# A change to a kernel

A Trainium2 kernel in raw Bass. Each change is traced through the code before it is run; then its result is given, and at the end why.

## The inputs

From the reference program:

~~~python
D_MODEL = 1024
BATCH = 1
SEQ = 256
DEPTH = 1
EPS = 1e-6
HG_HEADS = 8
HG_KDIM = 128
HG_VDIM = 128
HG_CHUNK = 64
HG_WIDTH_K = HG_HEADS * HG_KDIM
HG_WIDTH_V = HG_HEADS * HG_VDIM
MLA_HEADS = 8
MLA_Q_RANK = 384
MLA_KV_RANK = 256
MLA_NOPE = 128
MLA_ROPE = 64
MLA_VDIM = 128
MLA_QK_DIM = MLA_NOPE + MLA_ROPE
ROPE_THETA = 10000.0
Q_BLOCK = 128
N_BRANCH = 2
IN_SPLITS = (HG_WIDTH_K, HG_WIDTH_K, HG_WIDTH_V, HG_WIDTH_V, MLA_Q_RANK, MLA_KV_RANK, MLA_ROPE, D_MODEL, D_MODEL)
IN_COLS = sum(IN_SPLITS)
N_GROUPS = 8
EXPERTS_PER_GROUP = 8
N_EXPERTS = N_GROUPS * EXPERTS_PER_GROUP
TOP_K_IN_GROUP = 2
EXPERT_FF = 512
MOE_BLOCK = 128
HEAD_DIM = 64
MOBA_HEADS = 8
MOBA_BLOCK = 256
MOBA_TOPK = 3
MOBA_Q_CHUNK = 8
DSA_HEADS = 8
DSA_TOPK = 256
DSA_Q_CHUNK = 16
IDX_HEADS = 8
IDX_DIM = 64
MEM_LEN = 256
X_HEADS = 4
X_HEAD_DIM = 128
RMS_EPS = 1e-6
N_BRANCH_2 = 3
MOBA_W = MOBA_HEADS * HEAD_DIM
DSA_W = DSA_HEADS * HEAD_DIM
X_W = X_HEADS * X_HEAD_DIM
NEG_INF = -jnp.inf
def setup_inputs(seed=0):
    out = dict(first_inputs(seed))
    for name, value in second_inputs(seed + 1).items():
        if name != "x":
            out[name + "_2"] = value
    return out
def setup_inputs(seed=0):
    import zlib
    import numpy as np
    out = dict(_drawn_inputs(seed))
    spreads = {}
    factors = {'hg_out_norm_w': 3.606,
     'mla_q_norm_w': 8.0,
     'mla_kv_norm_w': 6.854,
     'router_group_b': 3.869,
     'router_expert_b': 8.0,
     'g_in_2': 5.936,
     'b_merge_2': 8.0,
     'g_mem_2': 8.0}
    for name, (base, spread) in spreads.items():
        noise = np.random.default_rng([zlib.crc32(name.encode()), seed]).standard_normal(out[name].shape)
        drawn = base * np.exp(spread * noise) if base else spread * noise
        out[name] = __import__('jax').numpy.asarray(drawn.astype(out[name].dtype))
    for name, factor in factors.items():
        out[name] = (out[name] * factor).astype(out[name].dtype)
    return out
~~~

## The kernel

This version passes the check below. Parts that the changes do not touch are left out, as marked.

~~~python
from contextlib import ExitStack
import numpy as np
import concourse.bass as bass
from concourse import mybir
F32 = mybir.dt.float32
F32R = mybir.dt.float32r
I32 = mybir.dt.int32
U32 = mybir.dt.uint32
ALU = mybir.AluOpType
ACT = mybir.ActivationFunctionType
AX = mybir.AxisListType
P = 128
S = 256
NT = S // P
D = 1024
KC = D // P
EPS = 1e-6
NEG = -1e30
USED = -3e38
SLOTS = 4
SLOT = 4096
HH = 8
XH = 4
HG_SCALE = 128 ** -0.5
MLA_Q, MLA_KV, MLA_ROPE = 384, 256, 64
MLA_SCALE = 192 ** -0.5
NG, NE_G, FF = 8, 8, 512
NEXP = NG * NE_G
CAP = 32
EG = 4
GROUPS = NEXP // EG
SEL = 128
TOPK = 64
LEVELS = [1, 2, 4, 8, 16, 32, 64]
C_ID, C_EPS, C_CAUS, C_LEV = 0, 128, 136, 264
C_TRI = C_LEV + 128 * (len(LEVELS) + 1)
C_ONE, C_IOTA, C_IOTA8, C_INVF, C_COS, C_SIN, C_REV8 = (C_TRI + x for x in (128, 256, 288, 296, 328, 392, 456))
NCONST = C_REV8 + 8
# ... lines 39 to 48 left out
        pair = (row // (2 * b) == col // (2 * b)) & (row % (2 * b) < b) & (col % (2 * b) >= b)
# ... lines 50 to 77 left out
def units_2():
    kv = [("xv", "w_mem_kv_2", 512, 512, 8)]
    u = [("iq", 4096), ("ikw", 4608), ("dq", 2048), ("dv", 3072), ("dk", 2560), ("mv", 1024), ("mq", 0),
         ("dg", 3584), ("mk", 512), ("mg", 1536)]
    u = kv + [(n, "w_in_2", c, 72 if n == "ikw" else 512, 8) for n, c in u]
    u += [("xq", "w_in_2", 4680, 512, 8), ("xg", "w_in_2", 5192, 512, 8)]
    u += [(f"gl{i}", "w_in_2", 5704 + 512 * i, 512, 8) for i in range(6)]
    u += [("um", "w_up_moba_2", 0, 1024, 4), ("ud", "w_up_dsa_2", 0, 1024, 4), ("ux", "w_up_cross_2", 0, 1024, 4)]
    u += [(f"w2{i}", "w_out_2", 512 * i, 512, 8) for i in range(2)]
    return u
UNITS_1, UNITS_2 = units_1(), units_2()
UNIT_XK = ("xk", "w_mem_kv_2", 0, 512, 8)
CAUSAL = [(0, 0, 8, 1), (1, 0, 4, 2), (1, 4, 4, 2)]
CROSS = [(0, 0, 4, 2), (1, 0, 4, 2)]
CHUNKS = [("mla", c) for c in CAUSAL] + [("dsa", c) for c in CAUSAL] + [("moba", c) for c in CAUSAL] + \
         [("cross", c) for c in CROSS]
def slots(kind, nh):
    return list(range(nh)) if kind == "cross" else [*range(0, nh, 2), *range(1, nh, 2)]
def index_at(i, nk):
    return i % 2, (i // 2) * nk
def plan():
    p = []
    def proj(*names):
        p.extend(("proj", n, "P") for n in names)
    def soft(g):
        p.extend([("scores", g, "A"), ("soft", g, "")])
    def turn(g, following, *names, then=()):
        p.append(("normal", g, ""))
        if following is not None:
            soft(following)
        p.append(("probsT", g, "B"))
        p.extend((x, n, "") for x, n in then)
        proj(*names)
        p.append(("pv", g, "B"))
# ... lines 112 to 147 left out
    p.append(("xT", 1, "A"))
    p.append(("xT", 2, "B"))
    proj("rt")
    p.append(("head", ("xk", 20), ""))
    p.append(("rank", 0, "A"))
    proj("xk")
    p.append(("moe", 0, ""))
    p.append(("stats", "mid", ""))
    proj("xv")
# ... lines 157 to 188 left out
PLAN = plan()
USE, FULL_AT = {}, {}
def count_uses():
    n = dict.fromkeys(("P0", "P1", "A", "B"), 0)
    turn = 0
    for name, arg, regions in PLAN:
        use = {}
        for r in regions:
            if r == "P":
                r, turn = f"P{turn}", 1 - turn
            n[r] += 1
            use[r] = n[r]
        USE[name, arg] = use
count_uses()
SEQ = {g: n for n, g in enumerate(arg for name, arg, _ in PLAN if name == "scores")}
AT = {n: g for g, n in SEQ.items()}
STEP_UNIT = {f"uq{i}{c}": f"uq{i}" for i in range(2) for c in "np"}
STEP_UNIT |= {n: "ukv" for n in ("kn0", "kn1", "vm0", "vm1")}
STEP_UNIT |= {f"u{c}{i}": f"u{c}" for c in "mdx" for i in range(2)}
LAST = {"uq0": "uq0p", "uq1": "uq1p", "ukv": "vm1", "um": "um1", "ud": "ud1", "ux": "ux1"}
CHUNKS_G = [("w1", 0), ("w1", 1), ("w3", 0), ("w3", 1), ("w2", 0), ("w2", 1)]
NC_G = len(CHUNKS_G)
PAIRS = GROUPS // 2
def build(nc, ins, out):
    with ExitStack() as ctx:
        def sb(name, shape, dt=F32):
            return ctx.enter_context(nc.sbuf_tensor(name, shape, dt))
        def sem(name):
            return ctx.enter_context(nc.semaphore(name))
        ring = sb("ring", [P, SLOTS, SLOT])
        X = sb("X", [P, NT, D])
        consts = sb("consts_sb", [P, NCONST])
        arena = sb("arena", [P, 14 * 2048])
        small = sb("small", [P, 512])
        columns = sb("columns_sb", [P, 200])
        vec, rbias = columns[:, 0:128], columns[:, 128:200]
        rope1 = sb("rope1", [P, 4, 64])
        rtw = sb("rtw", [P, KC, 72])[:, :, :]
        idx8 = sb("idx8", [P, 8], U32)
        ints = sb("ints", [P, 4], I32)
        def area(a, *shape, off=0):
            n = int(np.prod(shape))
            ap = arena[:, a * 2048 + off:a * 2048 + off + n]
            if len(shape) == 1:
                return ap
            names = "abcd"[:len(shape)]
            kw = {names[i]: shape[i] for i in range(len(shape))}
            return ap.rearrange(f"p ({' '.join(names)}) -> p {' '.join(names)}", **kw)
# ... lines 237 to 240 left out
        GA, GB, GH = area(9, KC, S), area(10, KC, S), area(11, NT, D)
        C = area(13, NT, 704)
# ... lines 243 to 254 left out
        xs = [area(10, KC, SEL, off=1024 * i) for i in range(2)]
        gs, hid, hidT = area(11, FF), area(11, FF, off=512), area(11, 4, P, off=1024)
        selTs = area(11, S, off=1536)
        ysb = area(13, D)
        selA = area(12, NT, EG, CAP, off=1088)
        selW = area(12, NT, EG, CAP, off=1344)
        L = area(12, NT, 72)
        lrow = area(12, NT, 8, off=256)
        PAD = NEXP + EG
        M, W, pos = area(12, NT, NEXP, off=512), area(12, NT, PAD, off=640), area(12, NT, PAD, off=776)
        memT = area(1, KC, S)
        wxk = area(10, KC, 512)
        mem = area(13, NT, D)
        xm, xo = area(0, NT, D), area(5, NT, D)
        qkT = {"iq": area(2, 4, S), "dq": area(2, 4, S, off=1024), "dk": area(3, 4, S),
# ... lines 270 to 275 left out
        xqT, xkT, xv = area(8, 4, S), area(13, 4, S, off=1024), area(9, NT, 512)
# ... lines 277 to 284 left out
        ps = {"P0": ctx.enter_context(nc.psum_tensor("psP0", [P, 1024], F32)),
              "P1": ctx.enter_context(nc.psum_tensor("psP1", [P, 1024], F32)),
              "A": ctx.enter_context(nc.psum_tensor("psA", [P, 1024], F32)),
              "B": ctx.enter_context(nc.psum_tensor("psB", [P, 1024], F32))}
        ident = consts[:, C_ID:C_ID + P]
# ... lines 290 to 311 left out
        rounds_ready = sem("rounds_ready")
        chunk_in = [sem(f"chunk_in_{i}") for i in range(4)]
        used = sem("used")
        rt_in, xk_in = sem("rt_in"), sem("xk_in")
        rt_scaled, wo_half, ffn_sums, tokens_ready = sem("rt_scaled"), sem("wo_half"), sem("ffn_sums"), sem("tokens_ready")
        sel_ready, pos_step = sem("sel_ready"), sem("pos_step")
        selW_ready, selT_full, selT_copied = sem("selW_ready"), sem("selT_full"), sem("selT_copied")
        gathered, xs_ready = sem("gathered"), sem("xs_ready")
        gate_read, hid_ready, turned, hidT_ready = sem("gate_read"), sem("hid_ready"), sem("turned"), sem("hidT_ready")
        no_rows = sem("no_rows")
        y_copied, scattered, added = sem("y_copied"), sem("scattered"), sem("added")
        o_summed, index_added = sem("o_summed"), sem("index_added")
        stream_scaled = sem("stream_scaled")
        ONE_UP = {"act": (gate_read, selT_copied, y_copied), "dve": (hid_ready, pos_step)}
        def one_up(e, name):
            for s in ONE_UP[name]:
                e.sem_inc(s, 1)
        stored = sem("stored")
        block = ctx.enter_context(nc.Block())
        def wait_full(e, key, region=None):
            for r, n in USE[key].items():
                if region in (None, r):
                    e.wait_ge(full[r], n)
        def wait_empty(e, key, region=None):
            for r, n in USE[key].items():
                if region in (None, r):
                    e.wait_ge(empty[r], n)
        def region_of(key):
            return list(USE[key])[0]
        def may_fill(e, key, region=None):
            for r, n in USE[key].items():
                if region in (None, r) and n > 1:
                    e.wait_ge(empty[r], n - 1)
        def bc(ap, shape, axis):
            return ap.unsqueeze(axis).broadcast_to(shape)
        unit_at = {}
        for lands, units in ((landed, UNITS_1), (landed2, UNITS_2)):
            for n, u in enumerate(units):
                unit_at[u[0]] = (n % SLOTS, lands[n % SLOTS], 16 * (n // SLOTS + 1), u)
        def unit_ap(name):
            if name == "xk":
                return wxk
            slot, _, _, (_, _, _, cols, kc) = unit_at[name]
            return ring[:, slot, 0:kc * cols].rearrange("p (k n) -> p k n", k=kc)
        def wait_unit(e, name):
            if name == "xk":
                e.wait_ge(xk_in, 16)
                return
            e.wait_ge(unit_at[name][1], unit_at[name][2])
        def chunk_stats(g):
            base = 64 + 24 * (SEQ[g] % 2)
            return [small[:, base + 8 * i:base + 8 * i + CHUNKS[g][1][2]] for i in range(3)]
        def chunk_of(c):
            return held[c % 4], chunk_in[c % 4]
        SCATTER = [(0, 0, 0), (0, 1, 512), (1, 0, 0), (1, 1, 512)]
        def moe_tensor(pe):
            zG, zU = ps["P0"][:, 0:512], ps["P0"][:, 512:1024]
            zY, zA, zH, zS = ps["P1"], ps["A"], ps["B"][:, 0:512], ps["B"][:, 512:768]
            def gather():
                for k in range(KC):
                    for t in range(NT):
                        mm = pe.matmul(zA[:, k * P:(k + 1) * P], xnf[:, t, k * P:(k + 1) * P],
                                       selA[:, t].rearrange("p j c -> p (j c)"), start=(t == 0), stop=(t == NT - 1))
                    if k % 4 == 3:
                        mm.then_inc(gathered, 1)
            def wait_chunk(pair, c):
                pe.wait_ge(chunk_in[c % 4], pair * 48 + 16 * (c // 4 + 1))
            def up(pair, c, z, x, half):
                wait_chunk(pair, c)
                for k in range(4):
                    for j in range(EG):
                        mm = pe.matmul(z[j * CAP:(j + 1) * CAP, :], x[:, 4 * half + k, j * CAP:(j + 1) * CAP],
                                       held[c % 4][:, j, k * 512:(k + 1) * 512],
                                       start=(half == 0 and k == 0), stop=(half == 1 and k == 3))
                mm.then_inc(used, 1)
            def down(pair, c, half):
                wait_chunk(pair, c)
                for f in range(2):
                    for cols in range(2):
                        for j in range(EG):
                            mm = pe.matmul(zY[j * CAP:(j + 1) * CAP, cols * 512:(cols + 1) * 512],
                                           hidT[:, 2 * half + f, j * CAP:(j + 1) * CAP],
                                           held[c % 4][:, j, f * D + cols * 512:f * D + (cols + 1) * 512],
                                           start=(half == 0 and f == 0), stop=(half == 1 and f == 1))
                mm.then_inc(used, 1)
            def scatter(parts):
                for n in parts:
                    t, half, c = SCATTER[n]
                    pe.matmul(zA[:, c:c + 512], selTs[:, t * P:(t + 1) * P],
                              ysb[:, half * 512:(half + 1) * 512], start=True, stop=True).then_inc(scattered, 1)
            wait_empty(pe, ("proj", "rt"))
            pe.wait_ge(tokens_ready, 1)
            pe.wait_ge(sel_ready, 1)
            wait_empty(pe, ("rank", 0))
            gather()
            pe.wait_ge(rounds_ready, 1)
            rounds = pe.value_load(ints[0:1, 2:3], min_val=0, max_val=S // CAP - 1) + 1
            pe.wait_ge(no_rows, 1)
            wait_empty(pe, ("proj", "xk"))
            with pe.Fori(0, rounds) as r:
                with pe.Fori(0, PAIRS) as q:
                    pair = pe.snap(r * PAIRS + q)
                    for u in range(2):
                        it = pe.snap(pair * 2 + u)
                        c = NC_G * u
                        pe.wait_ge(xs_ready, it * 2 + 1)
                        pe.wait_ge(gate_read, it + 1)
                        up(pair, c, zG, xs[u], 0)
                        pe.wait_ge(xs_ready, it * 2 + 2)
                        pe.wait_ge(y_copied, it + 1)
                        pe.wait_ge(selT_copied, it + 1)
                        scatter((0, 1))
                        up(pair, c + 1, zG, xs[u], 1)
                        pe.wait_ge(hid_ready, it + 1)
                        up(pair, c + 2, zU, xs[u], 0)
                        pe.wait_ge(added, it * 4 + 2)
                        scatter((2, 3))
                        up(pair, c + 3, zU, xs[u], 1)
                        pe.wait_ge(sel_ready, it + 2)
                        pe.wait_ge(added, it * 4 + 4)
                        gather()
                        pe.wait_ge(selW_ready, it + 1)
                        for t in range(NT):
                            mm = pe.transpose(zS[:, t * P:(t + 1) * P], selW[:, t].rearrange("p j c -> p (j c)"), ident)
                        mm.then_inc(selT_full, 1)
                        pe.wait_ge(hid_ready, it + 2)
                        for f in range(4):
                            mm = pe.transpose(zH[:, f * P:(f + 1) * P], hid[:, f * P:(f + 1) * P], ident)
                        mm.then_inc(turned, 1)
                        pe.wait_ge(hidT_ready, it + 1)
                        down(pair, c + 4, 0)
                        down(pair, c + 5, 1)
            last = pe.snap(rounds * GROUPS)
            pe.wait_ge(xs_ready, last * 2 + 2)
            pe.wait_ge(y_copied, last + 1)
            pe.wait_ge(selT_copied, last + 1)
            scatter((0, 1))
            pe.wait_ge(added, last * 4 + 2)
            scatter((2, 3))
            return rounds
        def moe_scalar(act):
            act.wait_ge(rounds_ready, 1)
            rounds = act.value_load(ints[0:1, 2:3], min_val=0, max_val=S // CAP - 1) + 1
            one_up(act, "act")
            with act.Fori(0, rounds) as r:
                with act.Fori(0, GROUPS) as g:
                    it = act.snap(r * GROUPS + g)
                    act.wait_ge(used, it * NC_G + 2)
                    act.wait_ge(hid_ready, it + 1)
                    act.activation(gs, ps["P0"][:, 0:512], ACT.Silu).then_inc(gate_read, 1)
                    act.wait_ge(selT_full, it + 1)
                    act.activation(selTs, ps["B"][:, 512:768], ACT.Copy).then_inc(selT_copied, 1)
                    act.wait_ge(turned, it + 1)
                    act.activation(hidT.rearrange("p f n -> p (f n)"), ps["B"][:, 0:512], ACT.Copy).then_inc(hidT_ready, 1)
                    act.wait_ge(used, it * NC_G + 6)
                    act.wait_ge(scattered, it * 4 + 4)
                    act.activation(ysb, ps["P1"][:, :], ACT.Copy).then_inc(y_copied, 1)
            return rounds
        def route(dve, link, tt):
            iota8 = consts[:, C_IOTA8:C_IOTA8 + 8]
            rev8 = consts[:, C_REV8:C_REV8 + 8]
            oneG, one0, one1 = (area(12, NT, 8, off=o) for o in (320, 336, 352))
            esel = area(12, NT, 8, off=368)
            place = area(12, NT, 8, off=384)
            rest = area(12, NT, 8, off=400)
            prod = area(12, NT, 8, 8, off=1600)
            rev2 = bc(rev8, [P, NT, 8], 1)
            first = small[:, 222:224]
            def first_of(row, top, one):
                link(dve.tensor_reduce(top, row, AX.X, ALU.max))
                for t in range(NT):
                    x = dve.scalar_tensor_tensor(out=place[:, t, :], in0=row[:, t, :], scalar=top[:, t:t + 1], in1=rev8,
                                                 op0=ALU.is_equal, op1=ALU.mult)
                link(x)
                link(dve.tensor_reduce(first, place, AX.X, ALU.max))
                link(tt(one, rev2, bc(first, [P, NT, 8], 2), ALU.is_equal))
            top_g, top_0, top_1 = small[:, 208:210], small[:, 212:214], small[:, 214:216]
            first_of(L[:, :, 0:8], top_g, oneG)
            link(tt(prod, L[:, :, 8:72].rearrange("p t (g e) -> p t e g", g=8), bc(oneG, [P, NT, 8, 8], 2), ALU.mult))
            link(dve.tensor_reduce(esel, prod, AX.X, ALU.add))
            first_of(esel, top_0, one0)
            link(dve.scalar_tensor_tensor(out=rest, in0=one0, scalar=USED, in1=esel, op0=ALU.mult, op1=ALU.add))
            first_of(rest, top_1, one1)
            link(tt(esel, one0, one1, ALU.add))
            tt(M.rearrange("p t (g e) -> p t g e", g=8), bc(oneG, [P, NT, 8, 8], 3), bc(esel, [P, NT, 8, 8], 2),
               ALU.mult).then_inc(rt_mask, 1)
            dve.tensor_scalar(small[:, 206:208], top_g, -1.0, None, ALU.mult).then_inc(rt_max, 1)
            tt(small[:, 216:218], top_1, top_0, ALU.subtract).then_inc(rt_max2, 1)
            wait_full(dve, ("rank", 0))
            z = ps["A"]
            p3 = pos[:, :, 0:NEXP]
            link(dve.scalar_tensor_tensor(out=p3, in0=z[:, 0:128].rearrange("p (t e) -> p t e", t=NT), scalar=1.0, in1=M,
                                          op0=ALU.add, op1=ALU.mult))
            select(dve, tt, slice(0, EG))
            link(dve.tensor_reduce(small[:, 220:221], z[:, 128:192], AX.X, ALU.max))
            dve.memset(small[:, 222:223], 0.0).then_inc(empty["A"], 1)
            link(dve.tensor_scalar(small[:, 220:221], small[:, 220:221], -float(CAP), None, ALU.add))
            link(dve.tensor_scalar(small[:, 224:232], iota8, float(CAP), small[:, 220:221], ALU.mult, ALU.is_lt))
            link(dve.tensor_reduce(small[:, 221:222], small[:, 224:232], AX.X, ALU.add))
            dve.tensor_copy(ints[:, 2:3], small[:, 221:222]).then_inc(rounds_ready, 1)
# ... lines 512 to 528 left out
        def select(dve, tt, columns):
            iota = consts[:, C_IOTA:C_IOTA + CAP].unsqueeze(1).unsqueeze(1).broadcast_to([P, NT, EG, CAP])
            p4 = pos[:, :, columns].unsqueeze(3).broadcast_to([P, NT, EG, CAP])
            tt(selA, iota, p4, ALU.is_equal).then_inc(sel_ready, 1)
        def experts(dve, link, tt):
# ... lines 534 to 536 left out
            def rows(it, x):
                for h in range(2):
                    dve.wait_ge(gathered, it * 2 + (h + 1))
                    tt(x[:, 4 * h:4 * h + 4, :], ps["A"][:, 512 * h:512 * h + 512].rearrange("p (k n) -> p k n", k=4),
                       bc(vec[:, V_FFN + 4 * h:V_FFN + 4 * h + 4], [P, 4, SEL], 2), ALU.mult).then_inc(xs_ready, 1)
            def add(it, *parts):
                for n in parts:
                    t, half, c = SCATTER[n]
                    dve.wait_ge(scattered, it * 4 + (n + 1))
                    dst = X[:, t, half * 512:(half + 1) * 512]
                    tt(dst, dst, ps["A"][:, c:c + 512], ALU.add).then_inc(added, 1)
            rows(0, xs[0])
            weigh(dve, link, tt)
            with dve.Fori(0, rounds) as r:
                with dve.Fori(0, PAIRS) as q:
                    for u in range(2):
                        it = dve.snap((r * PAIRS + q) * 2 + u)
                        first = q * (2 * EG) + u * EG
                        add(it, 0, 1)
                        dve.wait_ge(sel_ready, it + 1)
                        w4 = W[:, :, bass.ds(first, EG)].unsqueeze(3).broadcast_to([P, NT, EG, CAP])
                        tt(selW, selA, w4, ALU.mult).then_inc(selW_ready, 1)
                        dve.wait_ge(selW_ready, it + 1)
                        dve.wait_ge(pos_step, r + 1)
                        select(dve, tt, bass.ds(first + EG, EG))
                        add(it, 2, 3)
                        dve.wait_ge(used, it * NC_G + 4)
                        dve.wait_ge(gate_read, it + 2)
                        tt(hid, gs, ps["P0"][:, 512:1024], ALU.mult).then_inc(hid_ready, 1)
                        rows(it + 1, xs[1 - u])
                dve.wait_ge(sel_ready, r * GROUPS + (GROUPS + 1))
                dve.tensor_scalar(pos, pos, -float(CAP), None, ALU.add).then_inc(pos_step, 1)
            add(dve.snap(rounds * GROUPS), 0, 1, 2, 3)
            return rounds
        @block.sync
        def _(sp):
            for t in range(NT):
                sp.dma_start(X[:, t, :], ins["x"][0][t * P:(t + 1) * P, :]).then_inc(x_in, 16)
            def load(units, n):
                name, tensor, c0, cols, kc = units[n]
                if n >= SLOTS:
                    prev = units[n - SLOTS][0]
                    key = ("proj", LAST.get(prev, prev))
                    r = region_of(key)
                    sp.wait_ge(full[r], USE[key][r])
                slot, land, _, _ = unit_at[name]
                dst = ring[:, slot, 0:kc * cols].rearrange("p (k n) -> p k n", k=kc)
                src = ins[f"u_{name}"].rearrange("p (k n) -> p k n", k=kc)
                sp.dma_start(dst, src).then_inc(land, 16)
            for n in range(len(UNITS_1)):
                if n == 2:
                    sp.dma_start(consts[:, C_CAUS:], ins["consts"][:, C_CAUS:]).then_inc(masks_in, 16)
                if UNITS_1[n][0] == "wb0":
                    wait_full(sp, ("cnorm", 0))
                    sp.wait_ge(roped, 1)
                    sp.dma_start(mem[:, :, :], ins["mem_2"][0].rearrange("(t p) d -> p t d", p=P)).then_inc(mem_in, 16)
                load(UNITS_1, n)
            sp.dma_start(rtw[:, :, 0:8], ins["router_group_w"][0].rearrange("(k p) n -> p k n", p=P)).then_inc(rt_in, 16)
            sp.dma_start(rtw[:, :, 8:72], ins["router_expert_w"][0].rearrange("(k p) n -> p k n", p=P)).then_inc(rt_in, 16)
            wait_full(sp, ("proj", "wb1"))
            sp.dma_start(wrow, ins["final_norm_w"].unsqueeze(0).broadcast_to([P, D])).then_inc(row_in, 16)
            before_chunk = [("proj", "wb1"), ("proj", "wo0"), ("proj", "wo1"), ("proj", "wo1")]
            def pair_loads(r, q, peeled):
                for c in range(2 * NC_G):
                    if peeled and c < 4:
                        wait_full(sp, before_chunk[c])
                    else:
                        sp.wait_ge(used, r * (GROUPS * NC_G) + q * (2 * NC_G) + (c - 3))
                    src = ins["experts"][c] if peeled else ins["experts"][bass.ds(q * (2 * NC_G) + c, 1)].rearrange("a p n -> p (a n)")
                    sp.dma_start(held[c % 4].rearrange("p e n -> p (e n)"), src).then_inc(chunk_in[c % 4], 16)
                    if peeled and c == 0:
                        wait_empty(sp, ("proj", "wb1"))
                        sp.dma_start(wxk, ins["u_xk"].rearrange("p (k n) -> p k n", k=KC)).then_inc(xk_in, 16)
            pair_loads(0, 0, True)
            with sp.Fori(1, PAIRS) as q:
                pair_loads(0, q, False)
            sp.wait_ge(rounds_ready, 1)
            rounds = sp.value_load(ints[0:1, 2:3], min_val=0, max_val=S // CAP - 1) + 1
            with sp.If(rounds > 1):
                with sp.Fori(1, rounds) as r:
                    with sp.Fori(0, PAIRS) as q:
                        pair_loads(r, q, False)
            for n in range(len(UNITS_2)):
                if n < SLOTS:
                    sp.wait_ge(used, rounds * (GROUPS * NC_G) - (2 if n < 2 else 1))
                if UNITS_2[n][0] == "um":
                    sp.wait_ge(index_added, 6)
                    sp.dma_start(wrow_f, ins["g_final_2"].unsqueeze(0).broadcast_to([P, D])).then_inc(row_in, 16)
                load(UNITS_2, n)
            sp.wait_ge(normed, 5)
            sp.dma_start(out[0].rearrange("(t p) d -> p t d", p=P), xo[:, :, :]).then_inc(stored, 16)
            sp.wait_ge(stored, 16)
        @block.gpsimd
        def _(pool):
            pool.wait_ge(rounds_ready, 1)
            wait_full(pool, ("proj", "xk"))
            pool.memset(selTs, 0.0)
            pool.memset(ysb, 0.0).then_inc(no_rows, 1)
        @block.tensor
        def _(pe):
            def transposes(key, src_of, region, n, done=True):
                may_fill(pe, key, region)
                for i in range(n):
                    mm = pe.transpose(ps[region][:, i * P:(i + 1) * P], src_of(i), ident)
                mm.then_inc(full[region], 1)
            begun = {}
            def proj(key, name, lhs_of, rhs_of, kc, outs):
                r = region_of(key)
                dsts = outs(ps[r])
                if name not in begun:
                    may_fill(pe, key)
                stop_at = upto or len(dsts) * kc
                for i in range(begun.get(name, 0), stop_at):
                    o, k = i // kc, i % kc
                    mm = pe.matmul(dsts[o], lhs_of(o, k), rhs_of(o, k), start=(k == 0), stop=(k == kc - 1))
                begun[name] = stop_at
                if stop_at == len(dsts) * kc:
                    mm.then_inc(full[r], 1)
            def rows_out(cols):
                return lambda z: [z[:, t * 512:t * 512 + cols] for t in range(NT)]
            def feats_out(z):
                return [z[:, c * S:(c + 1) * S] for c in range(4)]
            def feature_major(key, name, src, kc=8, c0=0, stride=P):
                w = unit_ap(STEP_UNIT.get(name, name))
                proj(key, name, lambda o, k: w[:, k, c0 + o * stride:c0 + o * stride + P],
                     lambda o, k: src[:, k, :], kc, feats_out)
            def token_major(key, name, src, kc=8, w=None, cols=512):
                w = unit_ap(name) if w is None else w
                proj(key, name, lambda o, k: src[:, k, o * P:(o + 1) * P],
                     lambda o, k: w[:, k], kc, rows_out(cols))
            rope_n = {"iq": 1, "ik": 1, "dq": 2, "dk": 3, "mq": 4, "mk": 5}
            for name, arg, _ in PLAN:
# ... lines 669 to 672 left out
                if name == "norm":
                    if arg == "x":
                        pe.wait_ge(consts_in, 16)
                    pe.wait_ge(normed, {"x": 1, "mem": 3, "mid": 4}[arg])
                    src = {"x": xn, "mem": mem, "mid": xm}[arg]
                    for t, r in enumerate("AB"):
# ... lines 679 to 704 left out
                    def logits(t):
                        for k in range(KC):
                            mm = pe.matmul(z[:, t * 512:t * 512 + 72], hT[:, k, t * P:(t + 1) * P], rtw[:, k],
                                           start=(k == 0), stop=(k == KC - 1))
                        return mm
# ... lines 710 to 719 left out
                elif name == "proj":
                    unit = STEP_UNIT.get(arg, arg)
                    wait_unit(pe, unit)
                    if arg == "hf0":
                        wait_empty(pe, ("norm", "x"))
                    if arg in ("hf0", "hf1", "hq0", "hq1", "ga0", "ga1", "gb0", "gb1"):
                        feature_major(key, arg, hT)
# ... lines 727 to 751 left out
                    elif arg == "wo0":
                        wait_empty(pe, ("proj", "wb0"))
                        wait_empty(pe, ("proj", "wb1"))
                        token_major(key, arg, Y)
                    elif arg in ("iq", "dq", "dk", "dv", "mq", "mk", "mv"):
                        if arg == "iq":
                            wait_empty(pe, ("norm", "mid"))
                        token_major(key, arg, hT)
                    elif arg == "ikw":
                        token_major(key, arg, hT, cols=72)
                    elif arg in ("xq", "mg", "dg", "xg") or arg[:2] == "gl":
                        feature_major(key, arg, hT)
                    elif arg == "xk":
                        wait_empty(pe, ("norm", "mem"))
                        feature_major(key, arg, memT)
                    elif arg == "xv":
                        token_major(key, arg, memT)
                    elif arg[0] == "u":
# ... lines 770 to 820 left out
                elif name == "qkpT":
                    pe.wait_ge(roped, 3)
                    for t, r in enumerate("AB"):
                        may_fill(pe, key, r)
                        for i in range(4):
                            pe.transpose(ps[r][:, i * P:(i + 1) * P], qpe[:, t, i * P:(i + 1) * P], ident)
                        pe.transpose(ps[r][:, 4 * P:5 * P], kpe2[:, t, :], ident).then_inc(full[r], 1)
                elif name == "ropeT":
                    pe.wait_ge(roped, {"iq": 4, "ik": 5, "dq": 6, "dk": 7, "mq": 8, "mk": 9}[arg])
# ... lines 830 to 849 left out
                elif name == "scores":
# ... lines 851 to 857 left out
                        wait_empty(pe, ("ropeT", "mk"))
                    if arg == 9:
                        wait_empty(pe, ("proj", "xq"))
                        wait_empty(pe, ("proj", "xk"))
                    may_fill(pe, key)
                    nk = nb * P
                    for i, hl in enumerate(slots(kind, nh)):
# ... lines 865 to 905 left out
                elif name == "rank":
# ... lines 907 to 913 left out
                    pe.matmul(z[:, 128:192], one, M[:, 0, :], start=True, stop=False)
                    pe.matmul(z[:, 128:192], one, M[:, 1, :], start=False, stop=True).then_inc(full["A"], 1)
                elif name == "moe":
                    rounds = moe_tensor(pe)
        @block.scalar
        def _(act):
            n_seq = [0]
            def link(i):
                n_seq[0] += 1
                i.then_inc(act_seq, 1)
                act.wait_ge(act_seq, n_seq[0])
# ... lines 925 to 927 left out
            def square_sums(src, junk, n, col, width):
                for t in range(NT):
                    i = act.activation(junk(t), src(t), ACT.Square, accum_out=small[:, col + t:col + t + 1])
                    if t == NT - 1:
                        link(i)
                act.activation(small[:, col + 2:col + 4], small[:, col:col + 2], ACT.Sqrt, bias=eps,
                               scale=1.0 / width).then_inc(roots, 1)
            def evac_copy(key, dst, region=None, view=None, func=ACT.Copy, **kw):
                r = region or region_of(key)
                act.wait_ge(full[r], USE[key][r])
                act.activation(dst, view(ps[r]), func, **kw).then_inc(empty[r], 1)
            four = lambda z: z[:, :].rearrange("p (c n) -> p c n", c=4)
            rows = lambda z: z[:, :].rearrange("p (t n) -> p t n", t=2)
            for name, arg, _ in PLAN:
# ... lines 942 to 973 left out
                elif name == "stats":
                    act.wait_ge(added, rounds * (4 * GROUPS) + 4)
                    square_sums(lambda t: X[:, t, :], lambda t: xm[:, t, :], 3, 24, D)
                    act.wait_ge(stream_scaled, 1)
                    square_sums(lambda t: X[:, t, :], lambda t: xm[:, t, :], 3, 32, D)
                elif name == "proj":
                    if arg in ("hf0", "hf1"):
# ... lines 981 to 983 left out
                        if i == 0:
                            wait_full(act, ("norm", "x"))
                        act.activation(pre[:, 4 * i:4 * i + 4, :], four(ps[r]), ACT.Sigmoid).then_inc(empty[r], 1)
                    elif arg in ("hq0", "hq1"):
                        i = int(arg[2])
# ... lines 989 to 1014 left out
                        evac_copy(key, dv[:, :, :] if arg == "dv" else mv[:, :, :], view=rows)
                    elif arg in ("dg", "mg", "xg"):
                        evac_copy(key, sg[arg][:, :, :], view=four, func=ACT.Silu)
                    elif arg == "xk":
                        evac_copy(key, xkT[:, :, :], view=four)
                    elif arg == "xq":
                        evac_copy(key, xqT[:, :, :], view=four)
                    elif arg == "xv":
# ... lines 1023 to 1049 left out
                elif name == "qkpT":
                    for t, r in enumerate("AB"):
                        act.wait_ge(full[r], USE[key][r])
                        link(act.activation(qpeT[:, :, t * P:(t + 1) * P],
                                            ps[r][:, 0:512].rearrange("p (c n) -> p c n", c=4), ACT.Copy))
                        act.activation(kpeT[:, t * P:(t + 1) * P], ps[r][:, 512:640], ACT.Copy).then_inc(empty[r], 1)
                elif name == "ropeT":
                    for t, r in enumerate("AB"):
                        act.wait_ge(full[r], USE[key][r])
                        if arg == "ik":
                            act.activation(ikT[:, t * P:(t + 1) * P], ps[r][:, 0:P], ACT.Copy).then_inc(empty[r], 1)
                        else:
                            act.activation(qkT[arg][:, :, t * P:(t + 1) * P],
                                           ps[r][:, 0:512].rearrange("p (c n) -> p c n", c=4), ACT.Copy).then_inc(empty[r], 1)
                elif name == "index":
                    if arg >= 2:
# ... lines 1066 to 1106 left out
            def link(i):
                n_seq[0] += 1
                i.then_inc(dve_seq, 1)
                dve.wait_ge(dve_seq, n_seq[0])
            def tt(o, a, b, op):
                return dve.tensor_tensor(o, a, b, op)
            n_roots = [0]
            def inverse_root(col, n=2):
                n_roots[0] += 1
                dve.wait_ge(roots, n_roots[0])
                link(dve.reciprocal(small[:, col:col + n], small[:, col:col + n]))
            four = lambda z: z[:, :].rearrange("p (c n) -> p c n", c=4)
            rows = lambda z: z[:, :].rearrange("p (t n) -> p t n", t=2)
            def into_T(key, dst, wcol):
                for t, r in enumerate("AB"):
                    dve.wait_ge(full[r], USE[key][r])
                    tt(dst[:, :, t * P:(t + 1) * P], ps[r][:, :].rearrange("p (k n) -> p k n", k=KC),
                       bc(vec[:, wcol:wcol + KC], [P, KC, P], 2), ALU.mult).then_inc(empty[r], 1)
# ... lines 1125 to 1149 left out
            def blocks(ap, b):
                return ap.rearrange("p h (n b) -> p (h n) b", b=2 * b)
            n_roped = [0]
            def signal_roped(i):
                n_roped[0] += 1
                i.then_inc(roped, 1)
                dve.wait_ge(roped, n_roped[0])
# ... lines 1157 to 1443 left out
                        dve.tensor_copy(hT[:, 4:KC, P:S], ps["B"][:, 512:1024].rearrange("p (k n) -> p k n", k=4)).then_inc(empty["B"], 1)
# ... lines 1445 to 1463 left out
_AS_THEY_ARE = ["x", "mem_2", "router_group_w", "router_expert_w", "final_norm_w", "g_final_2"]
def laid_out(inputs):
    given = {name: np.ascontiguousarray(inputs[name]) for name in _AS_THEY_ARE}
    for name, tensor, c0, cols, kc in UNITS_1 + UNITS_2 + [UNIT_XK]:
        if tensor != "router":
            w = np.asarray(inputs[tensor])[0][:, c0:c0 + cols]
            given[f"u_{name}"] = np.ascontiguousarray(w.reshape(kc, P, cols).transpose(1, 0, 2)).reshape(P, kc * cols)
    columns = np.zeros((P, 200), np.float32)
    def put(at, v, k):
        columns[:, at:at + k] = np.asarray(v).reshape(k, P).T
    put(V_ATT, inputs["attn_norm_w"][0], 8)
    put(V_FFN, inputs["ffn_norm_w"][0], 8)
    put(V_IN2, inputs["g_in_2"][0], 8)
    put(V_MEM, inputs["g_mem_2"][0], 8)
    put(V_HGN, inputs["hg_out_norm_w"][0], 1)
    put(V_LB0, inputs["hg_lower_bound"][0], 8)
    put(V_LB1, inputs["hg_lower_bound"][1], 8)
    put(V_QN, inputs["mla_q_norm_w"][0], 3)
    put(V_KVN, inputs["mla_kv_norm_w"][0], 2)
    put(V_BM, inputs["b_merge_2"][0], 24)
    columns[:, 128:136] = np.asarray(inputs["router_group_b"])[0]
    columns[:, 136:200] = np.asarray(inputs["router_expert_b"])[0]
    given["columns"] = columns
    given["places"] = np.ascontiguousarray(np.asarray(inputs["positions"])[0].reshape(NT, P).T)
    given["consts"] = shape_constants()
    stream = np.empty((GROUPS, NC_G, P, EG, 2048), np.float32)
    for c, (which, half) in enumerate(CHUNKS_G):
        w = np.asarray(inputs[f"expert_{which}"])[0]
        rows = 2 if which == "w2" else 4
        w = w.reshape(GROUPS, EG, 2 * rows, P, -1)[:, :, half * rows:(half + 1) * rows]
        stream[:, c] = w.transpose(0, 3, 1, 2, 4).reshape(GROUPS, P, EG, 2048)
    given["experts"] = stream.reshape(GROUPS * NC_G, P, EG * 2048)
    return given
def kernel(**inputs):
    import concourse.bacc as bacc
    from concourse.bass_utils import run_bass_kernel_spmd
    nc = bacc.Bacc("TRN2", target_bir_lowering=False, num_devices=1)
    arrays, ins = {}, {}
    for name, a in laid_out(inputs).items():
        arrays[f"in_{name}"] = a
        ins[name] = nc.dram_tensor(f"in_{name}", a.shape, mybir.dt.from_np(a.dtype), kind="ExternalInput").ap()
    out = nc.dram_tensor("out_0", (1, S, D), F32, kind="ExternalOutput").ap()
    build(nc, ins, out)
    r = run_bass_kernel_spmd(nc, [arrays], core_ids=[0])
    return r.results[0]["out_0"]
~~~

## The check

Each version is built for the chip and then run in the instruction-level simulator with its race detector on. The run must end, and the outputs must be finite and agree with the reference within bounds. A version can fail by a data race, a semaphore race, a deadlock, NaN or inf, wrong values, a read of memory that it has not written, or a refusal by the build. The simulator fills memory that was never written with NaN and refuses most reads of bytes that still belong to an earlier tile.

## Change 1, to the kernel above

~~~diff
--- before.py
+++ after.py
@@ -148,9 +148,7 @@
     p.append(("xT", 1, "A"))
     p.append(("xT", 2, "B"))
     proj("rt")
-    p.append(("head", ("xk", 20), ""))
     p.append(("rank", 0, "A"))
-    proj("xk")
     p.append(("moe", 0, ""))
     p.append(("stats", "mid", ""))
     proj("xv")
@@ -222,6 +220,7 @@
         small = sb("small", [P, 512])
         columns = sb("columns_sb", [P, 200])
         vec, rbias = columns[:, 0:128], columns[:, 128:200]
+        spare = sb("spare", [P, SLOT])
         rope1 = sb("rope1", [P, 4, 64])
         rtw = sb("rtw", [P, KC, 72])[:, :, :]
         idx8 = sb("idx8", [P, 8], U32)
@@ -263,7 +262,7 @@
         PAD = NEXP + EG
         M, W, pos = area(12, NT, NEXP, off=512), area(12, NT, PAD, off=640), area(12, NT, PAD, off=776)
         memT = area(1, KC, S)
-        wxk = area(10, KC, 512)
+        wxk = spare[:, :].rearrange("p (k n) -> p k n", k=KC)
         mem = area(13, NT, D)
         xm, xo = area(0, NT, D), area(5, NT, D)
         qkT = {"iq": area(2, 4, S), "dq": area(2, 4, S, off=1024), "dk": area(3, 4, S),
@@ -312,7 +311,7 @@
         rounds_ready = sem("rounds_ready")
         chunk_in = [sem(f"chunk_in_{i}") for i in range(4)]
         used = sem("used")
-        rt_in, xk_in = sem("rt_in"), sem("xk_in")
+        rt_in, xk_in, xk_made, xk_copied = sem("rt_in"), sem("xk_in"), sem("xk_made"), sem("xk_copied")
         rt_scaled, wo_half, ffn_sums, tokens_ready = sem("rt_scaled"), sem("wo_half"), sem("ffn_sums"), sem("tokens_ready")
         sel_ready, pos_step = sem("sel_ready"), sem("pos_step")
         selW_ready, selT_full, selT_copied = sem("selW_ready"), sem("selT_full"), sem("selT_copied")
@@ -349,14 +348,9 @@
             for n, u in enumerate(units):
                 unit_at[u[0]] = (n % SLOTS, lands[n % SLOTS], 16 * (n // SLOTS + 1), u)
         def unit_ap(name):
-            if name == "xk":
-                return wxk
             slot, _, _, (_, _, _, cols, kc) = unit_at[name]
             return ring[:, slot, 0:kc * cols].rearrange("p (k n) -> p k n", k=kc)
         def wait_unit(e, name):
-            if name == "xk":
-                e.wait_ge(xk_in, 16)
-                return
             e.wait_ge(unit_at[name][1], unit_at[name][2])
         def chunk_stats(g):
             base = 64 + 24 * (SEQ[g] % 2)
@@ -407,40 +401,57 @@
             pe.wait_ge(rounds_ready, 1)
             rounds = pe.value_load(ints[0:1, 2:3], min_val=0, max_val=S // CAP - 1) + 1
             pe.wait_ge(no_rows, 1)
-            wait_empty(pe, ("proj", "xk"))
-            with pe.Fori(0, rounds) as r:
-                with pe.Fori(0, PAIRS) as q:
-                    pair = pe.snap(r * PAIRS + q)
-                    for u in range(2):
-                        it = pe.snap(pair * 2 + u)
-                        c = NC_G * u
-                        pe.wait_ge(xs_ready, it * 2 + 1)
-                        pe.wait_ge(gate_read, it + 1)
-                        up(pair, c, zG, xs[u], 0)
-                        pe.wait_ge(xs_ready, it * 2 + 2)
-                        pe.wait_ge(y_copied, it + 1)
-                        pe.wait_ge(selT_copied, it + 1)
-                        scatter((0, 1))
-                        up(pair, c + 1, zG, xs[u], 1)
-                        pe.wait_ge(hid_ready, it + 1)
-                        up(pair, c + 2, zU, xs[u], 0)
-                        pe.wait_ge(added, it * 4 + 2)
-                        scatter((2, 3))
-                        up(pair, c + 3, zU, xs[u], 1)
-                        pe.wait_ge(sel_ready, it + 2)
-                        pe.wait_ge(added, it * 4 + 4)
-                        gather()
-                        pe.wait_ge(selW_ready, it + 1)
-                        for t in range(NT):
-                            mm = pe.transpose(zS[:, t * P:(t + 1) * P], selW[:, t].rearrange("p j c -> p (j c)"), ident)
-                        mm.then_inc(selT_full, 1)
-                        pe.wait_ge(hid_ready, it + 2)
-                        for f in range(4):
-                            mm = pe.transpose(zH[:, f * P:(f + 1) * P], hid[:, f * P:(f + 1) * P], ident)
-                        mm.then_inc(turned, 1)
-                        pe.wait_ge(hidT_ready, it + 1)
-                        down(pair, c + 4, 0)
-                        down(pair, c + 5, 1)
+            def memory_keys(o):
+                pe.wait_ge(xk_copied, o) if o else pe.wait_ge(xk_in, 16)
+                for k in range(KC):
+                    mm = pe.matmul(ps["B"][:, 768:1024], wxk[:, k, o * P:(o + 1) * P], memT[:, k, :],
+                                   start=(k == 0), stop=(k == KC - 1))
+                mm.then_inc(xk_made, 1)
+            def two_groups(pair, first=False):
+                for u in range(2):
+                    it = 2 * pair + u if first else pe.snap(pair * 2 + u)
+                    c = NC_G * u
+                    pe.wait_ge(xs_ready, it * 2 + 1)
+                    pe.wait_ge(gate_read, it + 1)
+                    up(pair, c, zG, xs[u], 0)
+                    pe.wait_ge(xs_ready, it * 2 + 2)
+                    pe.wait_ge(y_copied, it + 1)
+                    pe.wait_ge(selT_copied, it + 1)
+                    if first:
+                        memory_keys(2 * u)
+                    scatter((0, 1))
+                    up(pair, c + 1, zG, xs[u], 1)
+                    pe.wait_ge(hid_ready, it + 1)
+                    up(pair, c + 2, zU, xs[u], 0)
+                    pe.wait_ge(added, it * 4 + 2)
+                    scatter((2, 3))
+                    up(pair, c + 3, zU, xs[u], 1)
+                    if first:
+                        memory_keys(2 * u + 1)
+                    pe.wait_ge(sel_ready, it + 2)
+                    pe.wait_ge(added, it * 4 + 4)
+                    gather()
+                    if first:
+                        pe.wait_ge(xk_copied, 2 * u + 2)
+                    pe.wait_ge(selW_ready, it + 1)
+                    for t in range(NT):
+                        mm = pe.transpose(zS[:, t * P:(t + 1) * P], selW[:, t].rearrange("p j c -> p (j c)"), ident)
+                    mm.then_inc(selT_full, 1)
+                    pe.wait_ge(hid_ready, it + 2)
+                    for f in range(4):
+                        mm = pe.transpose(zH[:, f * P:(f + 1) * P], hid[:, f * P:(f + 1) * P], ident)
+                    mm.then_inc(turned, 1)
+                    pe.wait_ge(hidT_ready, it + 1)
+                    down(pair, c + 4, 0)
+                    down(pair, c + 5, 1)
+            wait_empty(pe, ("norm", "mem"))
+            two_groups(0, True)
+            with pe.Fori(1, PAIRS) as q:
+                two_groups(pe.snap(q))
+            with pe.If(rounds > 1):
+                with pe.Fori(1, rounds) as r:
+                    with pe.Fori(0, PAIRS) as q:
+                        two_groups(pe.snap(r * PAIRS + q))
             last = pe.snap(rounds * GROUPS)
             pe.wait_ge(xs_ready, last * 2 + 2)
             pe.wait_ge(y_copied, last + 1)
@@ -453,19 +464,32 @@
             act.wait_ge(rounds_ready, 1)
             rounds = act.value_load(ints[0:1, 2:3], min_val=0, max_val=S // CAP - 1) + 1
             one_up(act, "act")
-            with act.Fori(0, rounds) as r:
-                with act.Fori(0, GROUPS) as g:
-                    it = act.snap(r * GROUPS + g)
-                    act.wait_ge(used, it * NC_G + 2)
-                    act.wait_ge(hid_ready, it + 1)
-                    act.activation(gs, ps["P0"][:, 0:512], ACT.Silu).then_inc(gate_read, 1)
-                    act.wait_ge(selT_full, it + 1)
-                    act.activation(selTs, ps["B"][:, 512:768], ACT.Copy).then_inc(selT_copied, 1)
-                    act.wait_ge(turned, it + 1)
-                    act.activation(hidT.rearrange("p f n -> p (f n)"), ps["B"][:, 0:512], ACT.Copy).then_inc(hidT_ready, 1)
-                    act.wait_ge(used, it * NC_G + 6)
-                    act.wait_ge(scattered, it * 4 + 4)
-                    act.activation(ysb, ps["P1"][:, :], ACT.Copy).then_inc(y_copied, 1)
+            def keys_copy(o):
+                act.wait_ge(xk_made, o + 1)
+                act.activation(xkT[:, o, :], ps["B"][:, 768:1024], ACT.Copy).then_inc(xk_copied, 1)
+            def one_group(it, first=False):
+                if first:
+                    keys_copy(2 * it)
+                act.wait_ge(used, it * NC_G + 2)
+                act.wait_ge(hid_ready, it + 1)
+                act.activation(gs, ps["P0"][:, 0:512], ACT.Silu).then_inc(gate_read, 1)
+                if first:
+                    keys_copy(2 * it + 1)
+                act.wait_ge(selT_full, it + 1)
+                act.activation(selTs, ps["B"][:, 512:768], ACT.Copy).then_inc(selT_copied, 1)
+                act.wait_ge(turned, it + 1)
+                act.activation(hidT.rearrange("p f n -> p (f n)"), ps["B"][:, 0:512], ACT.Copy).then_inc(hidT_ready, 1)
+                act.wait_ge(used, it * NC_G + 6)
+                act.wait_ge(scattered, it * 4 + 4)
+                act.activation(ysb, ps["P1"][:, :], ACT.Copy).then_inc(y_copied, 1)
+            one_group(0, True)
+            one_group(1, True)
+            with act.Fori(2, GROUPS) as g:
+                one_group(act.snap(g))
+            with act.If(rounds > 1):
+                with act.Fori(1, rounds) as r:
+                    with act.Fori(0, GROUPS) as g:
+                        one_group(act.snap(r * GROUPS + g))
             return rounds
         def route(dve, link, tt):
             iota8 = consts[:, C_IOTA8:C_IOTA8 + 8]
@@ -593,6 +617,7 @@
                 load(UNITS_1, n)
             sp.dma_start(rtw[:, :, 0:8], ins["router_group_w"][0].rearrange("(k p) n -> p k n", p=P)).then_inc(rt_in, 16)
             sp.dma_start(rtw[:, :, 8:72], ins["router_expert_w"][0].rearrange("(k p) n -> p k n", p=P)).then_inc(rt_in, 16)
+            sp.dma_start(wxk, ins["u_xk"].rearrange("p (k n) -> p k n", k=KC)).then_inc(xk_in, 16)
             wait_full(sp, ("proj", "wb1"))
             sp.dma_start(wrow, ins["final_norm_w"].unsqueeze(0).broadcast_to([P, D])).then_inc(row_in, 16)
             before_chunk = [("proj", "wb1"), ("proj", "wo0"), ("proj", "wo1"), ("proj", "wo1")]
@@ -604,9 +629,6 @@
                         sp.wait_ge(used, r * (GROUPS * NC_G) + q * (2 * NC_G) + (c - 3))
                     src = ins["experts"][c] if peeled else ins["experts"][bass.ds(q * (2 * NC_G) + c, 1)].rearrange("a p n -> p (a n)")
                     sp.dma_start(held[c % 4].rearrange("p e n -> p (e n)"), src).then_inc(chunk_in[c % 4], 16)
-                    if peeled and c == 0:
-                        wait_empty(sp, ("proj", "wb1"))
-                        sp.dma_start(wxk, ins["u_xk"].rearrange("p (k n) -> p k n", k=KC)).then_inc(xk_in, 16)
             pair_loads(0, 0, True)
             with sp.Fori(1, PAIRS) as q:
                 pair_loads(0, q, False)
@@ -629,7 +651,6 @@
         @block.gpsimd
         def _(pool):
             pool.wait_ge(rounds_ready, 1)
-            wait_full(pool, ("proj", "xk"))
             pool.memset(selTs, 0.0)
             pool.memset(ysb, 0.0).then_inc(no_rows, 1)
         @block.tensor
@@ -761,9 +782,6 @@
                         token_major(key, arg, hT, cols=72)
                     elif arg in ("xq", "mg", "dg", "xg") or arg[:2] == "gl":
                         feature_major(key, arg, hT)
-                    elif arg == "xk":
-                        wait_empty(pe, ("norm", "mem"))
-                        feature_major(key, arg, memT)
                     elif arg == "xv":
                         token_major(key, arg, memT)
                     elif arg[0] == "u":
@@ -858,7 +876,7 @@
                         wait_empty(pe, ("ropeT", "mk"))
                     if arg == 9:
                         wait_empty(pe, ("proj", "xq"))
-                        wait_empty(pe, ("proj", "xk"))
+                        pe.wait_ge(xk_copied, 4)
                     may_fill(pe, key)
                     nk = nb * P
                     for i, hl in enumerate(slots(kind, nh)):
@@ -1015,8 +1033,6 @@
                         evac_copy(key, dv[:, :, :] if arg == "dv" else mv[:, :, :], view=rows)
                     elif arg in ("dg", "mg", "xg"):
                         evac_copy(key, sg[arg][:, :, :], view=four, func=ACT.Silu)
-                    elif arg == "xk":
-                        evac_copy(key, xkT[:, :, :], view=four)
                     elif arg == "xq":
                         evac_copy(key, xqT[:, :, :], view=four)
                     elif arg == "xv":
@@ -1497,7 +1513,7 @@
 def kernel(**inputs):
     import concourse.bacc as bacc
     from concourse.bass_utils import run_bass_kernel_spmd
-    nc = bacc.Bacc("TRN2", target_bir_lowering=False, num_devices=1)
+    nc = bacc.Bacc("TRN2", target_bir_lowering=False, num_devices=1, dynamic_dma_scratch_size=512)
     arrays, ins = {}, {}
     for name, a in laid_out(inputs).items():
         arrays[f"in_{name}"] = a
~~~

### Trace

1. The hunks, in order.
 - Plan: drops `("head", ("xk", 20), "")` and `proj("xk")`, so the P0/P1 alternation flips from `proj("xv")` onward.
 - Buffers: adds `spare = sb("spare", [P, SLOT])` and moves `wxk` from areas 10-11 to it.
 - Semaphores: `xk_made` and `xk_copied` are new.
 - `unit_ap` and `wait_unit`: the "xk" branches go.
 - `moe_tensor`: `memory_keys` fills `ps["B"][:, 768:1024]`; the loops are split into pair 0, pairs 1.. and rounds 1...
 - `moe_scalar`: `keys_copy` fills `xkT`; groups 0 and 1 are peeled.
 - Sync: the `u_xk` load moves ahead of the first expert chunk.
 - Pool: `wait_full(pool, ("proj", "xk"))` goes.
 - Tensor and scalar steps: the xk branches go; score 9 waits for `xk_copied` 4.
 - `kernel`: `dynamic_dma_scratch_size=512`.

2. Plan. `count_uses` derives regions and counts from PLAN, and `may_fill`, `wait_full`, `wait_empty` and `load` look them up, so the flip carries through. Does any key ("proj","xk") remain? Every printed use is removed: pool, moe_tensor, PE step, score 9, ACT step. Left-out lines, among them three in `experts`, cannot be checked. `UNIT_XK` stays and still supplies `u_xk`.

3. The removed `wait_empty(pe, ("proj", "xk"))` also covered the P region that rt does not use. Its previous user is then the projection before rt, apparently wo1 from the printed order of chunk waits. Its result must enter X before the tokens that are gathered. The first write to P0 or P1 in the expert phase is `up(...)`, after `xs_ready` 1, which follows `gathered`, which follows `tokens_ready`. The evacuation of that region is upstream of this chain. After the expert phase, xv may now take the other region: P1 is drained by `y_copied, last + 1`; P0 by the multiply behind `hid_ready, it + 2`, which itself waited for `gate_read`. Either choice is safe.

4. Space of the printed buffers, in bytes per partition: ring 65536; X 8192; consts 1752 × 4 = 7008; arena 114688; small 2048; columns 800; rope1 1024; rtw 2304; idx8 and ints 48. That makes 201648. Spare adds 16384: 218032. The Trainium skill gives 229376 active and a 16384 scratch for DMA descriptors, leaving about 208 KiB, so the old reserve would not fit. If the argument reserves 512 bytes, 228864 of the active bytes remain, 10832 more than the printed buffers take. Does anything need the old scratch? The skill ties that carveout to descriptors generated by GPSIMD; printed DMAs are all on `sp`, and the pool block only does memsets. Lines 237-240 and others among the buffers are unseen, as is the builder's treatment of 512.

5. `wxk` shape: 4096 floats as [P, 8, 512], 16 KiB, equal to `u_xk`. Its only writer is the moved DMA, `xk_in` reaches 16, and `memory_keys(0)` waits for 16. The buffer has no earlier owner, so dropping `wait_empty(sp, ("proj", "wb1"))` exposes nothing there. `memT` is covered by `wait_empty(pe, ("norm", "mem"))`, and xv reads it after the expert phase, so it was already kept alive.

6. Pool. The lost wait protected `wxk` against `selTs` (area 11 from 1536) and `ysb` (area 13, 0 to 1024). With `wxk` gone, older owners count, among them `GH` in area 11 and `mem` in area 13. Pool still waits for `rounds_ready`, raised by DVE after `wait_full(dve, ("rank", 0))`. The PE reaches rank after the mem transposes (the old head of xk already sat before rank), and its matmuls complete in order. `GH` feeds work before `wo0`, which waits for wb1 to be emptied. Those reads precede `rounds_ready`.

7. `xs` in area 10 and `gs` in area 11 likewise no longer overlap `wxk`. Their writes follow `gathered` or `used`. `xkT` lies at area 13, 1024 to 2048; `ysb` ends at 1024. The remaining old owner is `mem`, whose transposes finished before `memory_keys`, and each `keys_copy` follows `xk_made`.

8. PSUM. psB holds 1024 floats per partition, two banks; 768:1024 shares bank 1 with `zS` at 512:768. Does PE write there while ACT reads?
 - u=0: `selT_copied` 1 comes from `one_up`; no transpose of this phase exists yet. `memory_keys(0)` makes `xk_made` 1. The next PE writes go to A and P0. `memory_keys(1)` waits for `xk_copied` 1. Before the `zS` transposes stands `xk_copied` 2.
 - u=1: `selT_copied` 2 means group 0's `selTs` copy has ended. `memory_keys(2)` waits for `xk_copied` 2, `memory_keys(3)` for 3, the transposes for 4.
 - Earlier use of B by xT: its printed evacuation is on DVE and feeds `hT`, hence the logits and `rounds_ready`.
 `zH` is in bank 0, so the `hidT` copy does not meet bank 1. No pair is left unordered.

9. Flags. The Trainium skill says `first_mm` clears the bits of the whole bank in the quadrants written. Do `memory_keys` and `zS` break each other? The eight k matmuls are contiguous on PE, with start at k=0 and stop at k=7. The `zS` data was copied before, and transposes come only after the keys were copied. No group is interrupted in this bank.

10. Values. `wxk[:, k, o*P:(o+1)*P]` against `memT[:, k, :]` is what `feature_major` did for output o; the result [128, 256] goes to `xkT[:, o, :]`. Four values of o, 0..3, are produced. The PSUM operands are read by ACT, a legal reader.

11. Deadlock, group 0. PE: gather, `xs_ready` 1 and 2, `up` chunk 0, `memory_keys(0)`. ACT: `one_up`, `keys_copy(0)`. PE: scatter, `up` chunk 1 (`used` 2), chunk 2, scatter, chunk 3 (`used` 4), `memory_keys(1)`. ACT: gs at `used` 2 with `hid_ready` 1 from the start, then `keys_copy(1)`. DVE's `add` needs only `scattered`; its hid needs `used` 4 and `gate_read` 2, both given before `keys_copy(1)`. PE then passes `xk_copied` 2, transposes; ACT copies `selTs`, `hidT`; PE downs chunks 4 and 5 (`used` 6); ACT sets `y_copied` 2.
 Group 1: PE needs `y_copied` 2 and `selT_copied` 2, both set, then `memory_keys(2)`; ACT starts with `keys_copy(2)`. The orders agree. Chunk 4 needs `used` 1, chunk 7 `used` 4: all met.

12. Loop cover. PE: pair 0, q from 1, then r≥1 with pair = r*PAIRS+q. ACT: groups 0, 1, 2 to 15, then r*GROUPS+g. A middle trip, pair 3: `it` 6 and 7 on PE, the same on ACT. The last pair 7 gives 14 and 15. With one round, `last` = 16, and `y_copied` 17 is 1 + 16. `memory_keys` does not touch `used`, so `it*NC_G` holds. `If(rounds > 1)` has the form sync already uses. `snap(q)` takes a bare loop value; whether that is accepted is not shown.

13. Score 9's wait for `xk_copied` 4 covers all four writes of `xkT`. `xk_made` and `xk_copied` have one incrementing engine each, so no wait can be met by a different increment.

14. No fault was found. The riskiest new access is the key product in the bank of `zS`; `pe.wait_ge(selT_copied, it + 1)` in front and `pe.wait_ge(xk_copied, 2 * u + 2)` behind close it. The residual risk is the space left by the 512 setting, and unseen lines. The forecast is that the version passes.

Verdict before the run: it passes the check (chance of passing: 82 in 100).

### Result

The version passed the check. It also gave the right result on a Trainium2 chip.

## Why change 1 passed

A near version failed with a data race:

~~~text
PsumBankConflict: PSUM bank conflict (core 0): PE WRITE(psB) and the earlier Activation READ(psB) both use PSUM bank 7, partitions 0-31, and nothing orders them: the earlier instruction is Activation instruction #80 and engine PE is only synchronized with Activation instructions through #78.
Prior Instruction I-3686 : ACT Activation wait:S[xk_made]>=2 out=[dt.float32@arena_set+27904:[[28672, 128], [1, 256]]] in=[dt.float32@psB_set+768:[[1024, 128], [1, 256]], 0, 1, 0] func=ActivationFunctionType.Copy  update:S[xk_copied]++1
[cut]
~~~

From that version to this one:

~~~diff
--- before.py
+++ after.py
@@ -415,9 +415,9 @@
                     pe.wait_ge(gate_read, it + 1)
                     up(pair, c, zG, xs[u], 0)
-                    if first:
-                        memory_keys(2 * u)
                     pe.wait_ge(xs_ready, it * 2 + 2)
                     pe.wait_ge(y_copied, it + 1)
                     pe.wait_ge(selT_copied, it + 1)
+                    if first:
+                        memory_keys(2 * u)
                     scatter((0, 1))
                     up(pair, c + 1, zG, xs[u], 1)
@@ -432,4 +432,6 @@
                     pe.wait_ge(added, it * 4 + 4)
                     gather()
+                    if first:
+                        pe.wait_ge(xk_copied, 2 * u + 2)
                     pe.wait_ge(selW_ready, it + 1)
                     for t in range(NT):
~~~

The easiest place to break is bank 7: `memory_keys` writes `ps["B"][:, 768:1024]`, and the `zS` transposes write 512:768 of the same bank. In group 0 ACT issues `keys_copy(0)`, the `gs` activation, then `keys_copy(1)`. PE needs only `xk_copied` 1 to issue `memory_keys(1)`, so nothing up to there tells PE that `keys_copy(1)` has finished reading. `pe.wait_ge(xk_copied, 2 * u + 2)` before the transposes supplies that: 2 in group 0, 4 in group 1.

The near version lacks this wait. Its message names an ACT read waiting on `xk_made` >= 2, which is `keys_copy(1)`: the output offset 27904 is 13*2048 + 1024 + 256. PE is ordered only through #78, likely `keys_copy(0)`, with #80 the unordered read. The PE write is likely the first `zS` transpose; the message does not print it. `selW_ready` comes from DVE, and `hid_ready` 2, which would bring `gate_read`, is waited for only after those transposes.

Disjoint columns do not help. The Trainium skill's PSUM page says two engines on one bank and quadrant collide whatever the addresses, so the same race would threaten a chip (not run).

The trace in hindsight. Step 8 decided it: it put `xk_copied` 2 and 4 before the transposes, the wait the near version lacks. Its "bank 1" is the second bank of psB, the message's bank 7.

Step 6 is false in "The lost wait protected `wxk` against `selTs` ... and `ysb`": the old `wxk` filled areas 10 and 11 (20480 to 24576), while `ysb` starts at 26624, so only `selTs` overlapped it. The step's own conclusion does not need that claim.

The byte sums of step 4 recount to 218032 and 10832 for the printed buffers; buffers in left-out lines come on top. The pass settles its doubt about the 512 setting, and step 12's about `snap(q)`. Steps 2, 3 and 6 leaned on left-out lines: `experts`, the use before rt, the plan order of the mem transposes and the `GH` reads.

To carry over. When a new matmul result is placed in unused columns of a PSUM bank that another engine drains, check that the next TensorE write anywhere in that bank waits for the last drain, not only for the drain before it.
